# A change to a kernel

A Trainium2 kernel in Tile for eight cores. Each change is traced through the code before it is run; then its result is given, and at the end why.

## The inputs

From the reference program:

~~~python
D_MODEL = 1024
BATCH = 1
SEQ = 256
DEPTH = 2
D_FF = 2816
GDN_HEADS = 8
GDN_DK = 128
GDN_DV = 128
GDN_CONV = 4
CHUNK = 64
CNV_CH = 1024
CNV_K = 31
W_Q = GDN_HEADS * GDN_DK
W_K = GDN_HEADS * GDN_DK
W_V = GDN_HEADS * GDN_DV
W_Z = GDN_HEADS * GDN_DV
W_BETA = GDN_HEADS
W_A = GDN_HEADS
W_GLU = 2 * CNV_CH
W_GATE = 2 * D_MODEL
SPLITS = [int(s) for s in np.cumsum([W_Q + W_K + W_V, W_Z, W_BETA, W_A, W_GLU])]
P_IN = W_Q + W_K + W_V + W_Z + W_BETA + W_A + W_GLU + W_GATE
RMS_EPS = 1e-6
LN_EPS = 1e-5
kernel_name = "hybrid_gdn_conformer_macaron_sandwich"
_drawn_inputs = setup_float32
def setup_float32(seed: int = 0) -> dict:
    key = jax.random.key(0)
    ks = iter(jax.random.split(key, 40))
    def nrm(shape, scale):
        return jax.random.normal(next(ks), shape, jnp.float32) * scale
    def gain(shape):
        return 1.0 + 0.02 * jax.random.normal(next(ks), shape, jnp.float32)
    L = DEPTH
    inp = {}
    inp["x"] = nrm((BATCH, SEQ, D_MODEL), 1.0)
    inp["ffn1_norm_pre"] = gain((L, D_MODEL))
    inp["ffn1_norm_post"] = gain((L, D_MODEL))
    inp["ffn1_w_in"] = nrm((L, D_MODEL, 2 * D_FF), D_MODEL ** -0.5)
    inp["ffn1_w_out"] = nrm((L, D_FF, D_MODEL), D_FF ** -0.5)
    inp["mix_norm_pre"] = gain((L, D_MODEL))
    inp["mix_norm_post"] = gain((L, D_MODEL))
    inp["mix_w_in"] = nrm((L, D_MODEL, P_IN), D_MODEL ** -0.5)
    inp["gdn_conv_w"] = nrm((L, GDN_CONV, W_Q + W_K + W_V), GDN_CONV ** -0.5)
    inp["gdn_a_log"] = jnp.log(jax.random.uniform(next(ks), (L, GDN_HEADS), jnp.float32, 1.0, 16.0))
    dt = jnp.exp(jax.random.uniform(next(ks), (L, GDN_HEADS), jnp.float32, np.log(1e-3), np.log(1e-1)))
    inp["gdn_dt_bias"] = dt + jnp.log(-jnp.expm1(-dt))
    inp["gdn_norm_w"] = gain((L, GDN_DV))
    inp["gdn_w_o"] = nrm((L, GDN_HEADS * GDN_DV, D_MODEL), (GDN_HEADS * GDN_DV) ** -0.5)
    inp["cnv_pw1_b"] = nrm((L, W_GLU), 0.02)
    inp["cnv_dw_w"] = nrm((L, CNV_K, CNV_CH), CNV_K ** -0.5)
    inp["cnv_dw_b"] = nrm((L, CNV_CH), 0.02)
    inp["cnv_ln_g"] = gain((L, CNV_CH))
    inp["cnv_ln_b"] = nrm((L, CNV_CH), 0.02)
    inp["cnv_w_o"] = nrm((L, CNV_CH, D_MODEL), CNV_CH ** -0.5)
    inp["cnv_b_o"] = nrm((L, D_MODEL), 0.02)
    inp["mix_w_out"] = nrm((L, D_MODEL, D_MODEL), D_MODEL ** -0.5)
    inp["ffn2_norm_pre"] = gain((L, D_MODEL))
    inp["ffn2_norm_post"] = gain((L, D_MODEL))
    inp["ffn2_w_in"] = nrm((L, D_MODEL, 2 * D_FF), D_MODEL ** -0.5)
    inp["ffn2_w_out"] = nrm((L, D_FF, D_MODEL), D_FF ** -0.5)
    return inp
def setup_float32(seed=0):
    import zlib
    import numpy as np
    out = dict(_drawn_inputs(seed))
    spreads = {}
    factors = {'ffn1_norm_post': 3.46,
     'mix_norm_post': 2.728,
     'gdn_norm_w': 10.726,
     'cnv_pw1_b': 3.37,
     'cnv_ln_g': 24.252,
     'cnv_ln_b': 23.626,
     'ffn2_norm_pre': 4.155,
     'ffn2_norm_post': 16.931,
     'cnv_b_o': 17.458}
    for name, (base, spread) in spreads.items():
        noise = np.random.default_rng([zlib.crc32(name.encode()), seed]).standard_normal(out[name].shape)
        drawn = base * np.exp(spread * noise) if base else spread * noise
        out[name] = __import__('jax').numpy.asarray(drawn.astype(out[name].dtype))
    for name, factor in factors.items():
        out[name] = (out[name] * factor).astype(out[name].dtype)
    return out
def setup_inputs():
    return {k: jnp.asarray(v).astype(jnp.bfloat16) for k, v in setup_float32(0).items()}
~~~

## The kernel

This version passes the check below. Lines that stand in the diff are not repeated here, as marked.

~~~python
import concourse.bass as bass
from concourse import mybir
F32 = mybir.dt.float32
BF = mybir.dt.bfloat16
I32 = mybir.dt.int32
AF = mybir.ActivationFunctionType
ALU = mybir.AluOpType
CORES = ("core_a", "core_b", "hbm")
GROUPS = [list(range(8))]
L = 2
NT = 128
T8 = NT // 8
BIG = 1.0e30
SILU_SET = "silu_and_others"
EXP_SET = "natural_log_exp_and_others"
def input_shard_spec():
    return {
        "ffn1_w_out": (None, CORES, None),
        "ffn2_w_out": (None, CORES, None),
        "gdn_w_o": (None, None, CORES),
        "cnv_w_o": (None, None, CORES),
        "mix_w_out": (None, CORES, None),
        "cnv_dw_w": (None, None, CORES),
        "cnv_dw_b": (None, CORES),
        "cnv_ln_g": (None, CORES),
        "cnv_ln_b": (None, CORES),
        "cnv_b_o": (None, CORES),
        "gdn_a_log": (None, CORES),
        "gdn_dt_bias": (None, CORES),
    }
def kernel(tc, ins, outs):
    from contextlib import ExitStack
    with ExitStack() as es:
        K(tc, ins, outs, es).run()
class K:
    def __init__(self, tc, ins, outs, es):
        self.tc, self.nc, self.ins, self.out = tc, tc.nc, ins, outs[0]
        self.es = es
        self.cp = es.enter_context(tc.sbuf_pool(name="const", bufs=1))
        self.wk = es.enter_context(tc.sbuf_pool(name="work", bufs=2))
        self.w1 = es.enter_context(tc.sbuf_pool(name="work1", bufs=1))
# ... lines 42 to 52 stand in the diff
        return self.mm.tile(shape, dt, name=f"pmm_{self.n}", tag="pmm")
# ... lines 54 to 71 stand in the diff
            inc = cc.remote_dma_broadcast_einops(dst, src, remote_sem=recv, repeat=pattern, **kw)
            cc.wait_inc(recv, inc, acquire=[dst])
    def alltoall(self, dst, src, pattern, g, **kw):
        with self.tc.collective(replica_groups=GROUPS, shared_outs=[dst], sems=1, stream=f"s{g}") as cc:
            (recv,) = cc.sems
            inc = cc.remote_dma_broadcast_einops(dst, src, remote_sem=recv, rearrange=pattern, **kw)
            cc.wait_inc(recv, inc, acquire=[dst])
    def load_x(self):
        nc, ins = self.nc, self.ins
        self.xtok = []
        for g in range(2):
            t = self.const([128, 1024], BF, f"xtok{g}")
            nc.sync.dma_start(out=t[:], in_=ins["x"][0, g * NT:(g + 1) * NT, :])
            self.xtok.append(t)
        self.xown = self.const([2 * T8, 1024], BF, "xown")
        for g in range(2):
            nc.scalar.dma_start(out=self.xown[g * T8:(g + 1) * T8, :],
                                in_=ins["x"][0, bass.ds(self.pid_a * T8 + g * NT, T8), :])
    def load_vectors(self):
        nc, ins, gp = self.nc, self.ins, self.nc.gpsimd
        pid = self.pid_p
        r1 = self.const([96, 128], BF, "rows1")
        self.norm_names = ["ffn1_norm_pre", "ffn1_norm_post", "mix_norm_pre", "mix_norm_post",
                           "ffn2_norm_pre", "ffn2_norm_post"]
        for i, n in enumerate(self.norm_names):
            gp.dma_start(out=r1[i * 16:(i + 1) * 16, :], in_=ins[n][:, :].rearrange("l (m p) -> (l m) p", p=128))
        r2 = self.const([100, 128], BF, "rows2")
        for s in range(3):
            gp.dma_start(out=r2[s * 8:(s + 1) * 8, :],
                         in_=ins["gdn_conv_w"][:, :, bass.ds(pid * 128 + s * 1024, 128)].rearrange("l t n -> (l t) n"))
        gp.dma_start(out=r2[24:86, :], in_=ins["cnv_dw_w"][:, :, :].rearrange("l t n -> (l t) n"))
        self.r2_at = {}
        for i, n in enumerate(["cnv_dw_b", "cnv_ln_g", "cnv_ln_b", "cnv_b_o"]):
            gp.dma_start(out=r2[86 + 2 * i:88 + 2 * i, :], in_=ins[n][:, :])
            self.r2_at[n] = 86 + 2 * i
        for i, n in enumerate(["pw_a", "pw_g"]):
            gp.dma_start(out=r2[94 + 2 * i:96 + 2 * i, :], in_=ins["cnv_pw1_b"][:, bass.ds(pid * 128 + i * 1024, 128)])
            self.r2_at[n] = 94 + 2 * i
        gp.dma_start(out=r2[98:100, :], in_=ins["gdn_norm_w"][:, :])
        self.r2_at["gdn_norm_w"] = 98
        ad = self.const([128, 2, 2], BF, "adcol")
# ... lines 113 to 150 stand in the diff
        return w, wba, wo[0], wo[1], t
    def build_consts(self):
        nc, gp = self.nc, self.nc.gpsimd
        idf = self.const([128, 128], F32, "identf")
        gp.memset(idf[:], 0.0)
        gp.affine_select(idf[:], idf[:], pattern=[[-1, 128]], compare_op=ALU.not_equal, fill=1.0, base=0, channel_multiplier=1)
        self.idf = idf
        self.idb = self.const([128, 128], BF, "identb")
        gp.tensor_copy(self.idb[:], idf[:])
        self.ones_mean = self.const([128, 128], BF, "ones_mean")
        gp.memset(self.ones_mean[:], 1.0 / 1024)
        self.ones_col = self.const([128, 1], BF, "ones_col")
# ... lines 163 to 168 stand in the diff
        gp.memset(zb[:], 0.0)
        self.zb = zb
        self.big1 = self.const([128, 128], BF, "big1")
        gp.affine_select(self.big1[:], zb[:], pattern=[[-1, 128]], compare_op=ALU.is_gt, fill=BIG, base=0, channel_multiplier=1)
        self.big2 = self.const([128, 128], BF, "big2")
        gp.affine_select(self.big2[:], zb[:], pattern=[[1, 128]], compare_op=ALU.is_ge, fill=-BIG, base=0, channel_multiplier=-1)
        mk = self.const([128, 7, 128], BF, "masks")
        gp.memset(mk[:], 0.0)
        for i in range(7):
            b = 1 << i
            v = mk[:, i, :].rearrange("p (n h b) -> p n h b", h=2, b=b)[:, :, 0, :]
            gp.memset(v, 1.0)
            nb = 128 // (2 * b)
            gp.affine_select(v, v, pattern=[[-2 * b, nb], [0, b]], compare_op=ALU.is_ge, fill=0.0, base=-b, channel_multiplier=1)
            gp.affine_select(v, v, pattern=[[2 * b, nb], [0, b]], compare_op=ALU.is_ge, fill=0.0, base=2 * b - 1, channel_multiplier=-1)
        self.masks = mk
    def build_vectors(self):
        nc, v = self.nc, self.nc.vector
        p1 = self.psm([128, 96], BF)
        nc.tensor.transpose(p1[:], self.r1[:], self.idb[0:96, 0:96])
        c1 = self.const([128, 6, 2, 8], F32, "cols1")
        v.tensor_copy(c1[:].rearrange("p a b c -> p (a b c)"), p1[:])
        for i in (1, 5):
            v.tensor_scalar(c1[:, i], c1[:, i], 0.5, None, op0=ALU.mult)
        self.nw = {n: c1[:, i] for i, n in enumerate(self.norm_names)}
        p2 = self.psm([128, 100], BF)
        nc.tensor.transpose(p2[:], self.r2[:], self.idb[0:100, 0:100])
# ... lines 196 to 202 stand in the diff
            dq = self.const([128, 3, 4, 128], BF, f"dq{l}")
            for s in range(3):
# ... lines 205 to 236 stand in the diff
        for m in range(8):
            nc.tensor.transpose(p[:, m, :], xn[:, m * 128:(m + 1) * 128], self.idb[:])
        h = self.work([128, 8, 128], BF, f"xc{g}")
        w = self.nw["ffn1_norm_pre"][:, 0, :]
        v.tensor_tensor(h[:], p[:], w.unsqueeze(2).to_broadcast([128, 8, 128]), op=ALU.mult)
        return [h[:, m, :] for m in range(8)]
    def own_x(self):
        nc, v = self.nc, self.nc.vector
        p = self.psm([128, 8, 2 * T8], BF)
        for m in range(8):
            nc.tensor.transpose(p[:, m, :], self.xown[:, m * 128:(m + 1) * 128], self.idb[0:2 * T8, 0:2 * T8])
        self.x = []
        for g in range(2):
            t = self.const([128, 8, T8], F32, f"x{g}")
            v.tensor_copy(t[:], p[:, :, g * T8:(g + 1) * T8])
            self.x.append(t)
    def ffn(self, h, w, wo, g):
        nc, v = self.nc, self.nc.vector
        hid = self.work([128, 3, NT], BF, "hid")
        for j in range(3):
            p = self.pmm([128, 2, NT])
            for half in range(2):
# ... lines 259 to 267 stand in the diff
            for m4 in range(4):
                m = hm * 4 + m4
                for j in range(3):
                    n = 128 if j < 2 else 96
                    nc.tensor.matmul(p[:, m4, :], wo[0:n, j, m * 128:(m + 1) * 128], hid[0:n, j, :], start=(j == 0), stop=(j == 2))
            self.evac_send(snd, p, hm, 1.0)
        return snd
    def evac_send(self, snd, p, hm, scale):
        o = snd[:, :, hm * 4:hm * 4 + 4, :]
        i = p[:].rearrange("p m (s t) -> p s m t", s=8)
        if hm == 0:
            self.nc.scalar.activation(o, i, AF.Copy, scale=scale)
        else:
            self.nc.vector.tensor_scalar(o, i, scale, None, op0=ALU.mult)
    def boundary(self, snd, g, l, post, pre, lpre):
        nc, v = self.nc, self.nc.vector
        rx = self.work([128, 8, 8 * T8], BF, f"xc{g}")
        self.alltoall(rx[:], snd[:].rearrange("p s m t -> p s (m t)"), "R p S f -> S p R f", g)
        pf = self.psm([128, 8, T8])
        for r in range(8):
            nc.tensor.matmul(pf[:].rearrange("p m t -> p (m t)"), self.idb[:], rx[:, r, :], start=(r == 0), stop=(r == 7))
        sq = self.work([128, 8, T8], BF, f"sq{g}")
        nc.scalar.activation(sq[:], pf[:], AF.Square)
        fw = self.work([128, 8, T8], F32, f"fw{g}")
        v.tensor_tensor(fw[:], pf[:], self.nw[post][:, l, :].unsqueeze(2).to_broadcast([128, 8, T8]), op=ALU.mult)
        r = self.rms(sq, g)
        x = self.x[g]
        v.tensor_tensor(fw[:], fw[:], r[:].unsqueeze(1).to_broadcast([128, 8, T8]), op=ALU.mult)
        v.tensor_tensor(x[:], x[:], fw[:], op=ALU.add)
        if pre is None:
            return None
        sq = self.work([128, 8, T8], BF, f"sq{g}")
        nc.scalar.activation(sq[:], x[:], AF.Square)
        xw = self.work([128, 8, T8], F32, f"fw{g}")
        v.tensor_tensor(xw[:], x[:], self.nw[pre][:, lpre, :].unsqueeze(2).to_broadcast([128, 8, T8]), op=ALU.mult)
        r = self.rms(sq, g)
        h = self.work([128, 8, T8], BF, f"hs{g}")
        v.tensor_tensor(h[:], xw[:], r[:].unsqueeze(1).to_broadcast([128, 8, T8]), op=ALU.mult)
        ev = self.work([128, 8, 8 * T8], BF, f"xc{g}")
        self.gather(ev[:], h[:].rearrange("p m t -> p (m t)"), "R p f -> S p R f", g)
        e = ev[:].rearrange("p r (m t) -> p r m t", m=8)
        return [e[:, :, m, :] for m in range(8)]
    def rms(self, sq, g):
        nc, v = self.nc, self.nc.vector
# ... lines 312 to 320 stand in the diff
        self.nc.gpsimd.memset(cq[:, :, 0:3], 0.0)
        cg = self.work([128, 30 + 2 * NT], BF, "cg")
        self.nc.gpsimd.memset(cg[:, 0:30], 0.0)
        return dict(l=l, cq=cq, cg=cg)
    def mix_decay(self, st, h, wba, g):
        nc, v, l = self.nc, self.nc.vector, st["l"]
        p2 = self.psm([2, 128])
        for k in range(8):
            nc.tensor.matmul(p2[:], wba[:, k, :], h[k], start=(k == 0), stop=(k == 7))
        ba = self.work([2, 128], F32, f"ba{g}")
# ... lines 331 to 347 stand in the diff
        nc.tensor.matmul(pc[:, 1:2], self.onesf[:], gc[:], start=True, stop=True)
        gcol = self.work([128, 3], F32, f"gcol{g}")
        v.tensor_copy(gcol[:, 0:1], pc[:, 0:1])
        v.tensor_scalar(gcol[:, 1:2], pc[:, 0:1], -1.0, None, op0=ALU.mult)
        v.tensor_copy(gcol[:, 2:3], pc[:, 1:2])
        pg = self.psm([128, 2, 128])
        gb = gc[:].to_broadcast([128, 128])
        nc.tensor.matmul(pg[:, 0, :], gb, self.triu[:], start=True, stop=False)
        nc.tensor.matmul(pg[:, 0, :], self.idb[:], self.big1[:], start=False, stop=True)
        nc.tensor.matmul(pg[:, 1, :], gb, self.triu[:], start=True, stop=False)
        nc.tensor.matmul(pg[:, 1, :], self.idb[:], self.big2[:], start=False, stop=True)
        dec = self.work([128, 2, 128], BF, f"dec{g}")
        nc.scalar.activation(dec[:, 0, :], pg[:, 0, :], AF.Exp, bias=gcol[:, 0:1], scale=-1.0)
        nc.scalar.activation(dec[:, 1, :], pg[:, 1, :], AF.Exp, bias=gcol[:, 1:2], scale=1.0)
# ... lines 362 to 369 stand in the diff
    def mix_qkv(self, st, h, w, g):
        nc, v, l = self.nc, self.nc.vector, st["l"]
        p = self.pmm([128, 3, NT])
        for s in range(3):
            self.proj(p[:, s, :], w, s, h)
        cq = st["cq"]
        nc.scalar.activation(cq[:, 0:2, 3 + g * NT:3 + (g + 1) * NT], p[:, 0:2, :], AF.Copy)
        v.tensor_copy(cq[:, 2, 3 + g * NT:3 + (g + 1) * NT], p[:, 2, :])
        p = self.pmm([128, 3, NT])
        for s in range(3):
            for t in range(4):
# ... lines 381 to 399 stand in the diff
        hc = self.work([128, NT], F32, f"hc{g}")
        nc.scalar.activation(hc[:], pc[:], AF.Identity, bias=self.col("cnv_dw_b", l))
        pt = self.psm([128, NT])
        nc.tensor.transpose(pt[:], hc[:], self.idf[:])
        ht = self.work([128, NT], F32, f"ht{g}")
        st2 = self.work([128, 2], F32, f"lnst{g}")
        junk = self.work([128, NT], BF, f"lnj{g}")
        nc.scalar.activation(ht[:], pt[:], AF.Identity, accum_out=st2[:, 0:1])
        nc.scalar.activation(junk[:], pt[:], AF.Square, accum_out=st2[:, 1:2])
        sall = self.work([128, 8, 2], F32, f"lnall{g}")
        self.gather(sall[:], st2[:], "R p f -> S p R f", g)
        mv = self.work([128, 4], F32, f"lnmv{g}")
        v.tensor_reduce(mv[:, 0:2], sall[:].rearrange("p r f -> p f r"), axis=mybir.AxisListType.X, op=ALU.add)
        v.tensor_scalar(mv[:, 0:2], mv[:, 0:2], 1.0 / 1024, None, op0=ALU.mult)
# ... lines 414 to 427 stand in the diff
    def mix_gates(self, st, h, w, g):
        nc, v, l = self.nc, self.nc.vector, st["l"]
        p = self.pmm([128, 3, NT])
        self.proj(p[:, 0, :], w, 3, h)
# ... lines 432 to 448 stand in the diff
        pa = self.psm([128, 258])
        nc.tensor.matmul(pa[:, 256:257], sq[:, 0, :], self.ones_col[:], start=True, stop=True)
        nc.tensor.matmul(pa[:, 257:258], sq[:, 1, :], self.ones_col[:], start=True, stop=True)
# ... lines 452 to 461 stand in the diff
        v.tensor_tensor(Ao[:, 0, :], A[:], self.masks[:, 0, :], op=ALU.mult)
        pz = self.psm([128, 128])
        nc.tensor.matmul(pz[:], Ao[:, 0, :], self.idb[:], start=True, stop=True)
        T = self.work([128, 128], BF, f"T{g}")
        v.tensor_tensor(T[:], self.idb[:], Ao[:, 0, :], op=ALU.subtract)
        W = self.work([128, 128], BF, f"W{g}")
        v.tensor_tensor(W[:], self.idb[:], pz[:], op=ALU.subtract)
        v.tensor_tensor(Ao[:, 1:7, :], A[:].unsqueeze(1).to_broadcast([128, 6, 128]), self.masks[:, 1:7, :], op=ALU.mult)
        for i in range(1, 7):
            pz = self.psm([128, 128])
            nc.tensor.matmul(pz[:], Ao[:, i, :], W[:], start=True, stop=True)
            Y = self.work([128, 128], BF, f"Y{g}")
            v.tensor_tensor(Y[:], self.idb[:], pz[:], op=ALU.subtract)
            pw = self.psm([128, 2, 128])
            nc.tensor.matmul(pw[:, 0, :], T[:], Y[:], start=True, stop=True)
            if i < 6:
                nc.tensor.matmul(pw[:, 1, :], Y[:], T[:], start=True, stop=True)
            W = self.work([128, 128], BF, f"W{g}")
            nc.scalar.activation(W[:], pw[:, 0, :], AF.Copy)
# ... lines 481 to 488 stand in the diff
        qk = self.work([128, 128], BF, f"qk{g}")
        v.tensor_tensor(qk[:], pa[:, 128:256], dec[:, 1, :], op=ALU.mult)
        pt = self.psm([128, 2, 128], BF)
        nc.tensor.transpose(pt[:, 0, :], vv, self.idb[:])
        vb = self.work([128, 128], BF, f"vb{g}")
        if g == 0:
            nc.tensor.transpose(pt[:, 1, :], k, self.idb[:])
            kd = self.work([128, 128], BF, f"kd{g}")
            v.tensor_scalar(kd[:], pt[:, 1, :], eg[:, 1:2], None, op0=ALU.mult)
            st["kd"] = kd
        v.tensor_scalar(vb[:], pt[:, 0, :], cs[:, 1:2], None, op0=ALU.mult)
        st[g, "W"], st[g, "qk"], st[g, "vb"], st[g, "cs"] = W, qk, vb, cs
    def mix_out(self, st, g, wcv, wgd, wmo):
        nc, v, l = self.nc, self.nc.vector, st["l"]
        W, qk, vb, cs, qkv, eg = (st[g, n] for n in ("W", "qk", "vb", "cs", "qkv", "eg"))
        if g == 1:
            S = st["S"]
            pk = self.psm([128, 2, 128])
            nc.tensor.matmul(pk[:, 0, :], qkv[:, 1, :], S[:], start=True, stop=True)
            nc.tensor.matmul(pk[:, 1, :], qkv[:, 0, :], S[:], start=True, stop=True)
            rhs = self.work([128, 128], BF, "rhs1")
            v.scalar_tensor_tensor(rhs[:], pk[:, 0, :], cs[:, 2:3], vb[:], op0=ALU.mult, op1=ALU.add)
            qs = self.work([128, 128], F32, "qs")
            v.tensor_scalar(qs[:], pk[:, 1, :], eg[:, 0:1], None, op0=ALU.mult)
        else:
            rhs = vb
        pv = self.psm([128, 128])
        nc.tensor.matmul(pv[:], W[:], rhs[:], start=True, stop=True)
        vn = self.work([128, 128], BF, f"vn{g}")
        nc.scalar.activation(vn[:], pv[:], AF.Copy)
        if g == 0:
            pS = self.psm([128, 128])
            nc.tensor.matmul(pS[:], st["kd"][:], vn[:], start=True, stop=True)
            S = self.work([128, 128], BF, "S")
            v.tensor_copy(S[:], pS[:])
            st["S"] = S
        po = self.psm([128, 128])
        nc.tensor.matmul(po[:], qk[:], vn[:], start=True, stop=True)
        o = po
        if g == 1:
            o = self.work([128, 128], F32, "osum")
            v.tensor_tensor(o[:], po[:], qs[:], op=ALU.add)
# ... lines 531 to 539 stand in the diff
        nc.tensor.transpose(pt[:], oz[:], self.idb[:])
        oT = self.work([128, 128], BF, f"oT{g}")
        v.tensor_scalar(oT[:], pt[:], self.col("gdn_norm_w", l), None, op0=ALU.mult)
# ... lines 543 to 549 stand in the diff
        cb = self.work([128, NT], F32, f"cb{g}")
        v.scalar_tensor_tensor(cb[:], pb[:], self.col("cnv_b_o", l), ga[:, 1, :], op0=ALU.add, op1=ALU.mult)
        pa = self.psm([128, NT])
        for k in range(8):
            nc.tensor.matmul(pa[:], wgd[:, k, :], eo[:, k, :], start=(k == 0), stop=(k == 7))
        ca = self.work([128, NT], F32, f"ca{g}")
        v.tensor_tensor(ca[:], pa[:], ga[:, 0, :], op=ALU.mult)
        comb = self.work([128, NT], BF, f"comb{g}")
        v.tensor_tensor(comb[:], ca[:], cb[:], op=ALU.add)
        snd = self.work([128, 8, 8, T8], BF, "send")
        for hm in range(2):
            p = self.pmm([128, 4, NT])
# ... lines 562 to 568 stand in the diff
        xb = self.work([128, 8, T8], BF, f"xb{g}")
        v.tensor_copy(xb[:], self.x[g][:])
        p = self.psm([T8, 8, 128], BF)
        for m in range(8):
            nc.tensor.transpose(p[:, m, :], xb[:, m, :], self.idb[:])
        xo = self.work([T8, 1024], BF, f"xc{g}")
        v.tensor_copy(xo[:], p[:].rearrange("p m t -> p (m t)"))
        fo = self.xtok[g]
        self.gather(fo[:], xo[:], "R p f -> S (R p) f", g)
        nc.sync.dma_start(out=self.out[0, g * NT:(g + 1) * NT, :], in_=fo[:])
    def run(self):
        nc = self.nc
        self.pid_s = nc.sync.partition_id()
# ... lines 582 to 604 stand in the diff
                self.mix_qkv(st, h[g], wm, g)
# ... lines 606 to 615 stand in the diff
~~~

## The check

Each version is built for the chip and then run in the instruction-level simulator with its race detector on. The run must end, and the outputs must be finite and agree with the reference within bounds. A version can fail by a data race, a semaphore race, a deadlock, NaN or inf, wrong values, a read of memory that it has not written, or a refusal by the build. The simulator fills memory that was never written with NaN and refuses most reads of bytes that still belong to an earlier tile. Tile gives a tile its slot at its first write; tiles of one tag take their slots in the order in which the code first writes them, while other ready work may be reordered; a deadlock over slots is found when the kernel is built. The race detector takes semaphore waits and drains, with what follows from them, as order. Queue order serves between TensorE's matmuls and transposes, except in the row-tile case below; on another engine it does not order a compute instruction's write after an earlier compute instruction's read, whatever the distance. It also counts as data races, when nothing orders them, two engines on one PSUM bank and 32-partition quadrant, reads included; two matmuls from different row tiles of one tiling mode into one bank and quadrant; and two Pool instructions in which different Q7 cores both read or both write the same 16 partitions, the cores being counted from each operand's start partition. A wait on an engine's compute instruction covers its earlier compute instructions. Most reads of SBUF or PSUM bytes last written under another tensor's name are refused, padding included.

## Change 1, to the kernel above

~~~diff
--- before.py
+++ after.py
@@ -42,11 +42,11 @@
         self.mm = es.enter_context(tc.psum_pool(name="mm", bufs=4))
         self.sm = es.enter_context(tc.psum_pool(name="sm", bufs=4))
         self.n = 0
-    def const(self, shape, dt, name):
-        return self.cp.tile(shape, dt, name=name)
+    def const(self, shape, dt, name, tag=None):
+        return self.cp.tile(shape, dt, name=name, tag=tag or name)
     def work(self, shape, dt, tag):
         self.n += 1
-        two = tag[:-1] in ("W", "T", "Y") or tag in ("send", "silu", "hid", "h0", "cq", "cg")
+        two = tag[:-1] in ("W", "T", "Y") or tag in ("send", "gsil", "sig_e", "sig_s", "hid", "h0", "cq", "cg")
         return (self.wk if two else self.w1).tile(shape, dt, name=f"{tag}_{self.n}", tag=tag)
     def pmm(self, shape, dt=F32):
         self.n += 1
@@ -54,18 +54,19 @@
     def psm(self, shape, dt=F32):
         self.n += 1
         return self.sm.tile(shape, dt, name=f"psm_{self.n}", tag="psm")
-    def newton(self, x, shape, tag):
-        v = self.nc.vector
-        y = self.work(shape, F32, tag + "_y")
-        v.tensor_scalar(y[:].bitcast(I32), x[:].bitcast(I32), -0.5, float(0x5F3759DF), op0=ALU.mult, op1=ALU.add)
-        for i in range(2):
-            t = self.work(shape, F32, tag + "_t")
-            v.scalar_tensor_tensor(t[:], y[:], -0.5, y[:], op0=ALU.mult, op1=ALU.mult)
-            v.tensor_tensor(t[:], t[:], x[:], op=ALU.mult)
-            y2 = self.work(shape, F32, tag + f"_y{i}")
-            v.scalar_tensor_tensor(y2[:], t[:], 1.5, y[:], op0=ALU.add, op1=ALU.mult)
-            y = y2
+    def rsq(self, x, shape, tag, eps, scale=1.0):
+        a = self.work(shape, F32, tag + "_l")
+        self.nc.scalar.activation(a[:], x, AF.Ln, bias=eps, scale=scale)
+        y = self.work(shape, F32, tag + "_r")
+        self.nc.scalar.activation(y[:], a[:], AF.Exp, scale=-0.5)
         return y
+    def sigmoid(self, x, shape, tag, scale=-1.0, bias=0.0, dt=F32):
+        e = self.work(shape, F32, tag + "_e")
+        self.nc.scalar.activation(e[:], x, AF.Exp, bias=bias, scale=scale)
+        self.nc.scalar.activation(e[:], e[:], AF.Ln, bias=1.0)
+        r = self.work(shape, dt, tag + "_s")
+        self.nc.scalar.activation(r[:], e[:], AF.Exp, scale=-1.0)
+        return r
     def gather(self, dst, src, pattern, g, **kw):
         with self.tc.collective(replica_groups=GROUPS, shared_outs=[dst], sems=1, stream=f"s{g}") as cc:
             (recv,) = cc.sems
@@ -113,38 +114,45 @@
         gp.dma_start(out=ad[:, 0, :], in_=ins["gdn_a_log"][:, :].rearrange("l o -> o l").to_broadcast([128, 2]))
         gp.dma_start(out=ad[:, 1, :], in_=ins["gdn_dt_bias"][:, :].rearrange("l o -> o l").to_broadcast([128, 2]))
         self.r1, self.r2, self.ad = r1, r2, ad
-    def load_ffn(self, name, l):
+    def load_ffn(self, name, l, gate=None):
         nc, ins = self.nc, self.ins
-        w = self.const([128, 8 * 704 + 32], BF, f"w_{name}_{l}")
+        w = self.const([128, 8 * 704 + 32], BF, f"w_{name}_{l}", "w_ffn1" if name == "ffn1" else None)
         nc.gpsimd.memset(w[:, 8 * 704:], 0.0)
+        if gate is not None:
+            nc.gpsimd.tensor_copy(w[:, 0:1], gate)
         wv = w[:, 0:8 * 704].rearrange("p (k n) -> p k n", k=8)
         src = ins[name + "_w_in"][l].rearrange("(k p) n -> p k n", p=128)
-        for k in range(0, 8, 2):
+        for k in range(8):
             for h in range(2):
-                nc.sync.dma_start(out=wv[:, k:k + 2, h * 352:(h + 1) * 352],
-                                  in_=src[:, k:k + 2, bass.ds(self.pid_s * 352 + h * 2816, 352)])
-        o = self.const([128, 3, 1024], BF, f"wo_{name}_{l}")
+                nc.sync.dma_start(out=wv[:, k:k + 1, h * 352:(h + 1) * 352],
+                                  in_=src[:, k:k + 1, bass.ds(self.pid_s * 352 + h * 2816, 352)])
+        o = self.const([128, 3, 1024], BF, f"wo_{name}_{l}", "wo_ffn1" if name == "ffn1" else None)
         so = ins[name + "_w_out"][l]
         for j in range(3):
             n = 128 if j < 2 else 96
-            nc.sync.dma_start(out=o[0:n, j, :], in_=so[j * 128:j * 128 + n, :])
+            for c in range(0, 1024, 512):
+                nc.sync.dma_start(out=o[0:n, j, c:c + 512], in_=so[j * 128:j * 128 + n, c:c + 512])
         return w, o
-    def load_mix(self, l):
+    def load_mix(self, l, gate=None):
         nc, ins = self.nc, self.ins
         w = self.const([128, 8, 8, 128], BF, f"w_mix_{l}")
         src = ins["mix_w_in"][l].rearrange("(k p) n -> p k n", p=128)
         ba = self.const([128, 8, 16], BF, f"w_ba_{l}")
+        if gate is not None:
+            nc.gpsimd.tensor_copy(ba[:, 0, 0:1], gate)
         nc.sync.dma_start(out=ba[:], in_=src[:, :, 4096:4112])
         wba = self.const([128, 8, 2], BF, f"w_bas_{l}")
         nc.vector.tensor_copy(wba[:, :, 0:1], ba[:, :, bass.ds(self.pid_v, 1)])
         nc.vector.tensor_copy(wba[:, :, 1:2], ba[:, :, bass.ds(self.pid_v + 8, 1)])
         offs = [0, 1024, 2048, 3072, 4112, 5136, 6160, 7184]
         for s in (0, 1, 2, 4, 5, 3, 6, 7):
-            nc.sync.dma_start(out=w[:, s], in_=src[:, :, bass.ds(self.pid_s * 128 + offs[s], 128)])
+            for k in range(0, 8, 4):
+                nc.sync.dma_start(out=w[:, s, k:k + 4], in_=src[:, k:k + 4, bass.ds(self.pid_s * 128 + offs[s], 128)])
         wo = []
         for n in ("cnv_w_o", "gdn_w_o"):
             t = self.const([128, 8, 128], BF, f"{n}_{l}")
-            nc.sync.dma_start(out=t[:], in_=ins[n][l].rearrange("(k p) n -> p k n", p=128))
+            for k in range(0, 8, 4):
+                nc.sync.dma_start(out=t[:, k:k + 4], in_=ins[n][l].rearrange("(k p) n -> p k n", p=128)[:, k:k + 4])
             wo.append(t)
         t = self.const([128, 1024], BF, f"mix_w_out_{l}")
         nc.sync.dma_start(out=t[:], in_=ins["mix_w_out"][l])
@@ -163,6 +171,10 @@
         gp.memset(self.ones_col[:], 1.0)
         self.onesf = self.const([128, 128], F32, "onesf")
         gp.memset(self.onesf[:], 1.0)
+        self.eps6 = self.const([128, 1], F32, "eps6")
+        gp.memset(self.eps6[:], 1e-6)
+        self.eps5 = self.const([128, 1], F32, "eps5")
+        gp.memset(self.eps5[:], 1e-5)
         self.triu = self.const([128, 128], F32, "triu")
         gp.affine_select(self.triu[:], self.onesf[:], pattern=[[1, 128]], compare_op=ALU.is_ge, fill=0.0, base=0, channel_multiplier=-1)
         zb = self.const([128, 128], BF, "zb")
@@ -196,7 +208,8 @@
         c2 = self.const([128, 100], F32, "cols2")
         v.tensor_copy(c2[:], p2[:])
         self.c2 = c2
-        v.tensor_scalar(c2[:, 96:98], c2[:, 96:98], 0.5, None, op0=ALU.mult)
+        self.c2n = self.const([128, 100], F32, "cols2n")
+        v.tensor_scalar(self.c2n[:], c2[:], -1.0, None, op0=ALU.mult)
         self.dq, self.dc = [], []
         cq = c2[:, 0:24].rearrange("p (s l t) -> p s l t", s=3, l=2)
         for l in range(L):
@@ -205,32 +218,30 @@
                 v.tensor_tensor(dq[:, s], self.idf[:].unsqueeze(1).to_broadcast([128, 4, 128]),
                                 cq[:, s, l, :].unsqueeze(2).to_broadcast([128, 4, 128]), op=ALU.mult)
             dc = self.const([128, 31, 128], BF, f"dc{l}")
-            v.scalar_tensor_tensor(dc[:], self.idf[:].unsqueeze(1).to_broadcast([128, 31, 128]), 0.5,
-                                   c2[:, 24 + 31 * l:55 + 31 * l].unsqueeze(2).to_broadcast([128, 31, 128]),
-                                   op0=ALU.mult, op1=ALU.mult)
+            v.tensor_tensor(dc[:], self.idf[:].unsqueeze(1).to_broadcast([128, 31, 128]),
+                            c2[:, 24 + 31 * l:55 + 31 * l].unsqueeze(2).to_broadcast([128, 31, 128]), op=ALU.mult)
             self.dq.append(dq)
             self.dc.append(dc)
         adf = self.const([128, 2, 2], F32, "adf")
         v.tensor_copy(adf[:], self.ad[:])
         self.dtb = adf[:, 1, :]
-        nc.scalar.preload_act_table_set(EXP_SET)
         ea = self.const([128, 2], F32, "nega")
         nc.scalar.activation(ea[:], adf[:, 0, :], AF.Exp)
         v.tensor_scalar(ea[:], ea[:], -1.0, None, op0=ALU.mult)
         self.nega = ea
-        nc.scalar.preload_act_table_set(SILU_SET)
     def col(self, name, l):
         a = self.r2_at[name] + l
         return self.c2[:, a:a + 1]
+    def ncol(self, name, l):
+        a = self.r2_at[name] + l
+        return self.c2n[:, a:a + 1]
     def first(self, g):
         nc, v = self.nc, self.nc.vector
         xt = self.xtok[g]
         junk = self.work([128, 1024], BF, f"xc{g}")
         ss = self.work([128, 1], F32, "ss0")
         nc.scalar.activation(junk[:], xt[:], AF.Square, accum_out=ss[:])
-        xe = self.work([128, 1], F32, "xe0")
-        v.tensor_scalar(xe[:], ss[:], 1.0 / 1024, 1e-6, op0=ALU.mult, op1=ALU.add)
-        r = self.newton(xe, [128, 1], "n0")
+        r = self.rsq(ss[:], [128, 1], "n0", self.eps6[:], 1.0 / 1024)
         xn = self.work([128, 1024], BF, "xn")
         v.tensor_scalar(xn[:], xt[:], r[:], None, op0=ALU.mult)
         p = self.pmm([128, 8, 128], BF)
@@ -259,9 +270,11 @@
                 for k in range(8):
                     c = k * 704 + half * 352 + j * 128
                     nc.tensor.matmul(p[:, half, :], w[:, c:c + 128], h[k], start=(k == 0), stop=(k == 7))
-            s = self.work([128, NT], BF, "silu")
-            nc.scalar.activation(s[:], p[:, 0, :], AF.Silu)
-            v.tensor_tensor(hid[:, j, :], s[:], p[:, 1, :], op=ALU.mult)
+            gs = self.work([128, NT], F32, "gsil")
+            sg = self.sigmoid(p[:, 0, :], [128, NT], "sig")
+            nc.vector.tensor_copy(gs[:], p[:, 0, :])
+            v.tensor_tensor(gs[:], gs[:], p[:, 1, :], op=ALU.mult)
+            v.tensor_tensor(hid[:, j, :], sg[:], gs[:], op=ALU.mult)
         snd = self.work([128, 8, 8, T8], BF, "send")
         for hm in range(2):
             p = self.pmm([128, 4, NT])
@@ -312,9 +325,7 @@
         ps = self.psm([128, T8])
         for m in range(8):
             nc.tensor.matmul(ps[:], self.ones_mean[:], sq[:, m, :], start=(m == 0), stop=(m == 7))
-        xe = self.work([128, T8], F32, f"xe{g}")
-        v.tensor_scalar(xe[:], ps[:], 1e-6, None, op0=ALU.add)
-        return self.newton(xe, [128, T8], f"nb{g}")
+        return self.rsq(ps[:], [128, T8], f"nb{g}", self.eps6[:])
     def mix_alloc(self, l):
         v = self.nc.vector
         cq = self.work([128, 3, 3 + 2 * NT], BF, "cq")
@@ -331,17 +342,17 @@
         v.tensor_copy(ba[:], p2[:])
         p = self.psm([128, 2])
         nc.tensor.transpose(p[:], ba[:], self.idf[0:2, 0:2])
-        y = self.work([128, 4], F32, f"dy{g}")
-        v.tensor_scalar(y[:, 0:1], p[:, 1:2], self.dtb[:, l:l + 1], None, op0=ALU.add)
-        v.scalar_tensor_tensor(y[:, 1:2], y[:, 0:1], -1.0, y[:, 0:1], op0=ALU.mult, op1=ALU.min)
-        beta = self.work([128, 1], F32, f"beta{g}")
-        nc.scalar.activation(beta[:], p[:, 0:1], AF.Tanh, scale=0.5)
-        v.tensor_scalar(beta[:], beta[:], 0.5, 0.5, op0=ALU.mult, op1=ALU.add)
-        nc.scalar.preload_act_table_set(EXP_SET)
-        nc.scalar.activation(y[:, 2:3], y[:, 1:2], AF.Exp)
-        nc.scalar.activation(y[:, 3:4], y[:, 2:3], AF.Ln, bias=1.0)
+        y = self.work([128, 2, 2], F32, f"dy{g}")
+        lb = self.work([128, 2], F32, f"lb{g}")
+        v.tensor_scalar(y[:, 0, 1:2], p[:, 1:2], self.dtb[:, l:l + 1], None, op0=ALU.add)
+        v.scalar_tensor_tensor(y[:, 1, 1:2], y[:, 0, 1:2], -1.0, y[:, 0, 1:2], op0=ALU.mult, op1=ALU.min)
+        v.tensor_scalar(y[:, 1, 0:1], p[:, 0:1], -1.0, None, op0=ALU.mult)
+        nc.scalar.activation(lb[:], y[:, 1, :], AF.Exp)
+        nc.scalar.activation(lb[:], lb[:], AF.Ln, bias=1.0)
+        nlb = self.work([128, 1], F32, f"nlb{g}")
+        v.tensor_scalar(nlb[:], lb[:, 0:1], -1.0, None, op0=ALU.mult)
         gc = self.work([128, 1], F32, f"gc{g}")
-        v.scalar_tensor_tensor(gc[:], y[:, 0:1], 0.0, y[:, 3:4], op0=ALU.max, op1=ALU.add)
+        v.scalar_tensor_tensor(gc[:], y[:, 0, 1:2], 0.0, lb[:, 1:2], op0=ALU.max, op1=ALU.add)
         v.tensor_scalar(gc[:], gc[:], self.nega[:, l:l + 1], None, op0=ALU.mult)
         pc = self.psm([128, 2])
         nc.tensor.matmul(pc[:, 0:1], self.triu[:], gc[:], start=True, stop=True)
@@ -362,8 +373,7 @@
         eg = self.work([128, 2], F32, f"eg{g}")
         nc.scalar.activation(eg[:, 0:1], gcol[:, 0:1], AF.Exp)
         nc.scalar.activation(eg[:, 1:2], gcol[:, 1:2], AF.Exp, bias=gcol[:, 2:3])
-        nc.scalar.preload_act_table_set(SILU_SET)
-        st[g, "beta"], st[g, "dec"], st[g, "eg"] = beta, dec, eg
+        st[g, "nlb"], st[g, "dec"], st[g, "eg"] = nlb, dec, eg
     def proj(self, p, w, s, h):
         for k in range(8):
             self.nc.tensor.matmul(p, w[:, s, k, :], h[k], start=(k == 0), stop=(k == 7))
@@ -381,19 +391,17 @@
                 nc.tensor.matmul(p[:, s, :], self.dq[l][:, s, t, :], cq[:, s, g * NT + t:g * NT + t + NT],
                                  start=(t == 0), stop=(t == 3))
         qkv = self.work([128, 3, NT], BF, f"qkv{g}")
-        nc.scalar.activation(qkv[:], p[:], AF.Silu)
+        sg = self.sigmoid(p[:], [128, 3, NT], "qsig")
+        v.tensor_tensor(qkv[:], p[:], sg[:], op=ALU.mult)
         st[g, "qkv"] = qkv
     def mix_glu(self, st, h, w, g):
         nc, v, l = self.nc, self.nc.vector, st["l"]
         p = self.pmm([128, 2, NT])
         self.proj(p[:, 1, :], w, 5, h)
         self.proj(p[:, 0, :], w, 4, h)
-        th = self.work([128, NT], F32, f"th{g}")
-        nc.scalar.activation(th[:], p[:, 1, :], AF.Tanh, bias=self.col("pw_g", l), scale=0.5)
-        u = self.work([128, NT], F32, f"u{g}")
-        nc.scalar.activation(u[:], p[:, 0, :], AF.Identity, bias=self.col("pw_a", l))
+        sg = self.sigmoid(p[:, 1, :], [128, NT], "gsig", bias=self.ncol("pw_g", l))
         cg = st["cg"]
-        v.scalar_tensor_tensor(cg[:, 30 + g * NT:30 + (g + 1) * NT], th[:], 1.0, u[:], op0=ALU.add, op1=ALU.mult)
+        v.scalar_tensor_tensor(cg[:, 30 + g * NT:30 + (g + 1) * NT], p[:, 0, :], self.col("pw_a", l), sg[:], op0=ALU.add, op1=ALU.mult)
         pc = self.psm([128, NT])
         for t in range(31):
             nc.tensor.matmul(pc[:], self.dc[l][:, t, :], cg[:, g * NT + t:g * NT + t + NT], start=(t == 0), stop=(t == 30))
@@ -414,14 +422,17 @@
         v.tensor_tensor(mv[:, 2:3], mv[:, 0:1], mv[:, 0:1], op=ALU.mult)
         xe = self.work([128, 1], F32, f"lnxe{g}")
         v.tensor_tensor(xe[:], mv[:, 1:2], mv[:, 2:3], op=ALU.subtract)
-        v.tensor_scalar(xe[:], xe[:], 0.0, 1e-5, op0=ALU.max, op1=ALU.add)
-        r = self.newton(xe, [128, 1], f"ln{g}")
+        v.tensor_scalar(xe[:], xe[:], 0.0, None, op0=ALU.max)
+        r = self.rsq(xe[:], [128, 1], f"ln{g}", self.eps5[:])
         yt = self.work([128, NT], BF, f"yt{g}")
         v.tensor_scalar(yt[:], ht[:], mv[:, 0:1], r[:], op0=ALU.subtract, op1=ALU.mult)
         pt = self.psm([128, NT], BF)
         nc.tensor.transpose(pt[:], yt[:], self.idb[:])
         cs = self.work([128, NT], BF, f"cs{g}")
-        nc.scalar.activation(cs[:], pt[:], AF.Silu, bias=self.col("cnv_ln_b", l), scale=self.col("cnv_ln_g", l))
+        sg = self.sigmoid(pt[:], [128, NT], "lsig", scale=self.ncol("cnv_ln_g", l), bias=self.ncol("cnv_ln_b", l))
+        ya = self.work([128, NT], F32, f"lny{g}")
+        v.tensor_scalar(ya[:], pt[:], self.col("cnv_ln_g", l), self.col("cnv_ln_b", l), op0=ALU.mult, op1=ALU.add)
+        v.tensor_tensor(cs[:], ya[:], sg[:], op=ALU.mult)
         ec = self.work([128, 8, NT], BF, f"ec{g}")
         self.gather(ec[:], cs[:], "R p f -> S p R f", g)
         st[g, "ec"] = ec
@@ -432,17 +443,18 @@
         self.proj(p[:, 1, :], w, 6, h)
         self.proj(p[:, 2, :], w, 7, h)
         zt = self.work([128, NT], BF, f"zt{g}")
-        nc.scalar.activation(zt[:], p[:, 0, :], AF.Silu)
+        sg = self.sigmoid(p[:], [128, 3, NT], "zsig", dt=F32)
+        v.tensor_tensor(zt[:], p[:, 0, :], sg[:, 0, :], op=ALU.mult)
         pz = self.psm([128, NT], BF)
         nc.tensor.transpose(pz[:], zt[:], self.idb[:])
         z = self.work([128, NT], BF, f"z{g}")
         v.tensor_copy(z[:], pz[:])
         ga = self.work([128, 2, NT], F32, f"ga{g}")
-        nc.scalar.activation(ga[:], p[:, 1:3, :], AF.Tanh, scale=0.5)
+        nc.gpsimd.tensor_copy(ga[:], sg[:, 1:3, :])
         st[g, "z"], st[g, "ga"] = z, ga
     def mix_solve(self, st, g):
         nc, v = self.nc, self.nc.vector
-        qkv, beta, dec, eg = (st[g, n] for n in ("qkv", "beta", "dec", "eg"))
+        qkv, nlb, dec, eg = (st[g, n] for n in ("qkv", "nlb", "dec", "eg"))
         q, k, vv = qkv[:, 0, :], qkv[:, 1, :], qkv[:, 2, :]
         sq = self.work([128, 2, NT], BF, f"qsq{g}")
         v.tensor_tensor(sq[:], qkv[:, 0:2, :], qkv[:, 0:2, :], op=ALU.mult)
@@ -452,10 +464,9 @@
         nc.tensor.matmul(pa[:, 0:128], k, k, start=True, stop=True)
         nc.tensor.matmul(pa[:, 128:256], k, q, start=True, stop=True)
         cs = self.work([128, 6], F32, f"gcs{g}")
-        ks = self.work([128, 1], F32, f"gks{g}")
-        v.tensor_scalar(ks[:], pa[:, 257:258], 1e-6, None, op0=ALU.add)
-        v.reciprocal(cs[:, 0:1], ks[:])
-        v.tensor_tensor(cs[:, 0:1], cs[:, 0:1], beta[:], op=ALU.mult)
+        lk = self.work([128, 1], F32, f"lk{g}")
+        nc.scalar.activation(lk[:], pa[:, 257:258], AF.Ln, bias=self.eps6[:])
+        nc.scalar.activation(cs[:, 0:1], lk[:], AF.Exp, bias=nlb[:], scale=-1.0)
         A = self.work([128, 128], BF, f"A{g}")
         v.scalar_tensor_tensor(A[:], pa[:, 0:128], cs[:, 0:1], dec[:, 0, :], op0=ALU.mult, op1=ALU.mult)
         Ao = self.work([128, 7, 128], BF, f"Ao{g}")
@@ -481,8 +492,7 @@
             if i < 6:
                 T = self.work([128, 128], BF, f"T{g}")
                 v.tensor_copy(T[:], pw[:, 1, :])
-        rk = self.newton(ks, [128, 1], f"rk{g}")
-        v.tensor_tensor(cs[:, 1:2], rk[:], beta[:], op=ALU.mult)
+        nc.scalar.activation(cs[:, 1:2], lk[:], AF.Exp, bias=nlb[:], scale=-0.5)
         v.tensor_tensor(cs[:, 2:3], cs[:, 0:1], eg[:, 0:1], op=ALU.mult)
         v.tensor_scalar(cs[:, 2:3], cs[:, 2:3], -1.0, None, op0=ALU.mult)
         v.tensor_scalar(cs[:, 3:4], pa[:, 256:257], 1e-6, 128.0 * 1e-6, op0=ALU.add, op1=ALU.mult)
@@ -531,9 +541,7 @@
         junk = self.work([128, 128], BF, f"oj{g}")
         so = self.work([128, 1], F32, f"so{g}")
         nc.scalar.activation(junk[:], o[:], AF.Square, accum_out=so[:])
-        xe = self.work([128, 1], F32, f"oxe{g}")
-        v.scalar_tensor_tensor(xe[:], so[:], 1.0 / 128, cs[:, 3:4], op0=ALU.mult, op1=ALU.add)
-        r = self.newton(xe, [128, 1], f"on{g}")
+        r = self.rsq(so[:], [128, 1], f"on{g}", cs[:, 3:4], 1.0 / 128)
         oz = self.work([128, 128], BF, f"oz{g}")
         v.scalar_tensor_tensor(oz[:], o[:], r[:], st[g, "z"][:], op0=ALU.mult, op1=ALU.mult)
         pt = self.psm([128, 128], BF)
@@ -543,7 +551,6 @@
         eo = self.work([128, 8, NT], BF, f"eo{g}")
         self.gather(eo[:], oT[:], "R p f -> S p R f", g)
         ga, ec = st[g, "ga"], st[g, "ec"]
-        v.tensor_scalar(ga[:], ga[:], 1.0, None, op0=ALU.add)
         pb = self.psm([128, NT])
         for k in range(8):
             nc.tensor.matmul(pb[:], wcv[:, k, :], ec[:, k, :], start=(k == 0), stop=(k == 7))
@@ -562,7 +569,7 @@
             for m4 in range(4):
                 m = hm * 4 + m4
                 nc.tensor.matmul(p[:, m4, :], wmo[:, m * 128:(m + 1) * 128], comb[:], start=True, stop=True)
-            self.evac_send(snd, p, hm, 0.5)
+            self.evac_send(snd, p, hm, 1.0)
         return snd
     def finish(self, g):
         nc, v = self.nc, self.nc.vector
@@ -582,23 +589,22 @@
         self.pid_a = nc.scalar.partition_id()
         self.pid_p = nc.gpsimd.partition_id()
         self.pid_v = nc.vector.partition_id()
+        nc.scalar.preload_act_table_set(EXP_SET)
         self.load_x()
         self.load_vectors()
         self.build_consts()
-        W = []
-        for l in range(L):
-            f1 = self.load_ffn("ffn1", l)
-            if l == 0:
-                self.build_vectors()
-            mx = self.load_mix(l)
-            f2 = self.load_ffn("ffn2", l)
-            W.append((f1, mx, f2))
+        f1 = self.load_ffn("ffn1", 0)
+        self.build_vectors()
+        mx = self.load_mix(0)
         h = [self.first(g) for g in range(2)]
         self.own_x()
         for l in range(L):
-            (w1, wo1), (wm, wba, wcv, wgd, wmo), (w2, wo2) = W[l]
+            last = l == L - 1
+            w1, wo1 = f1
             snd = [self.ffn(h[g], w1, wo1, g) for g in range(2)]
             h = [self.boundary(snd[g], g, l, "ffn1_norm_post", "mix_norm_pre", l) for g in range(2)]
+            w2, wo2 = self.load_ffn("ffn2", l, gate=h[0][0][:, 0, 0:1])
+            wm, wba, wcv, wgd, wmo = mx
             st = self.mix_alloc(l)
             for g in range(2):
                 self.mix_decay(st, h[g], wba, g)
@@ -606,10 +612,15 @@
                 self.mix_glu(st, h[g], wm, g)
                 self.mix_solve(st, g)
                 self.mix_gates(st, h[g], wm, g)
-            snd = [self.mix_out(st, g, wcv, wgd, wmo) for g in range(2)]
+            snd = [None, None]
+            for g in range(2):
+                snd[g] = self.mix_out(st, g, wcv, wgd, wmo)
+                if g == 0 and not last:
+                    f1 = self.load_ffn("ffn1", l + 1, gate=snd[0][:, 0, 0, 0:1])
             h = [self.boundary(snd[g], g, l, "mix_norm_post", "ffn2_norm_pre", l) for g in range(2)]
+            if not last:
+                mx = self.load_mix(l + 1, gate=h[0][0][:, 0, 0:1])
             snd = [self.ffn(h[g], w2, wo2, g) for g in range(2)]
-            last = l == L - 1
             h = [self.boundary(snd[g], g, l, "ffn2_norm_post", None if last else "ffn1_norm_pre", l + 1) for g in range(2)]
         for g in range(2):
             self.finish(g)
~~~

### Trace

1. Hunks, in order.
- `const` takes an optional tag. The two-buffer list drops `silu` and gains `gsil`, `sig_e`, `sig_s`.
- `newton` becomes `rsq` (Ln, then Exp at -0.5). A new `sigmoid` does Exp, in-place Ln with bias 1, then Exp at -1.
- `load_ffn` and `load_mix` get an optional gate and smaller DMAs. ffn1 weights of both layers share tags `w_ffn1` and `wo_ffn1`.
- New constants `eps6`, `eps5` and `c2n`. The 0.5 factors leave `c2`, `dc` and the `mix_out` evacuation.
- `first`, `rms`, the layer norm and the `mix_out` norm use `rsq`.
- SiLU and the gates use `sigmoid`; beta becomes the logarithm `nlb`.
- `run` loads layer 1 later, gated by `h[0]` or `snd[0]`, and preloads `EXP_SET` once.

2. Shared weight tags. The const pool has bufs=1, so the layer-1 `w_ffn1` tile needs the layer-0 tile released. Its first write is `memset(w[:, 8 * 704:], 0.0)`, called after `mix_out` for g=0, and all layer-0 ffn1 matmuls precede that in the code. None of them depends on the new tile, so there is no cycle. Is every byte that is read rewritten under the new name? The DMAs cover k=0..7 and h=0,1 in 352-column pieces, which is 0..5631, and the memset covers 5632..5663. The furthest matmul read is k=7, half=1, j=2: c = 4928+352+256 = 5536, ending at 5664, exactly the tile's end. For `o`, j=2 writes 96 rows and `wo[0:n, j, ...]` reads 96. This closes.

3. Gates. `h[0][0]` is `e[:, :, 0, :]`, shape [128,8,16], so `[:, 0, 0:1]` is [128,1]. `snd[0][:, 0, 0, 0:1]` is [128,1], and so is `ba[:, 0, 0:1]`. All are SBUF bf16, legal for GpSimd. The copy lands in column 0, then the DMA for k=0, h=0 overwrites it; Tile tracks that write-after-write. `h[0]` lives in `xc0`; its next holder is written after the gate read in code order, so the slot waits for that reader. No wait points backwards.

4. Space. Sharing ffn1 saves 11328 + 6144 = 17472 bytes per partition. The larger growth is gsil/sig_e/sig_s (3072), qsig (3072), zsig (3072), gsig and lsig (2048), lny (1024) and c2n (400), about 12.7 KB, with `th`, `u`, `silu` and the newton tiles removed. The growth is below the saving.

5. `rsq` operands. `ss[:]`, `ps[:]`, `xe[:]` and `so[:]` are SBUF or PSUM inputs on ScalarE, which reads both. The biases are [128,1] fp32; `eps6` and `eps5` are set in `build_consts` before `first` is called. For the output norm the bias is `cs[:, 3:4]`, written in `mix_solve` as (sum of q squares + 1e-6)*128e-6, and scale 1/128 reproduces the removed `xe`. The Ln arguments are positive. This closes.

6. Beta and the decay. `y[:, 1, 0:1]` is -b and `y[:, 1, 1:2]` is -|a|. Exp and Ln(1+.) read only `y[:, 1, :]`, both of whose columns are written; `y[:, 0, 0:1]` is neither written nor read. `nlb` is the log of sigmoid(b). Then exp(-lk + nlb) = beta/ks and exp(-0.5 lk + nlb) = beta/sqrt(ks). These match the old values.

7. Factors of one half. Formerly `dc` held 0.5 with (tanh+1)*u; now `sg` is the whole sigmoid and `dc` has no half. The `ga` gates were tanh+1 with 0.5 at the evacuation; now they are sigmoids with 1.0. `pw_g` lost its half and `ncol` gives the negative bias, so exp(-(x+b)) is right. `lsig` has scale -g and bias -b, also right. `c2n` is formed in `build_vectors`, after `c2` is copied, so it is written before use.

8. PSUM readers. In `ffn`, ScalarE reads `p[:, 0, :]` and VectorE copies it; Tile orders two engines on one bank. Each VectorE instruction has one PSUM tensor input: `gs` is in SBUF, as are `sg` and `ya`. `ga` is copied by GpSimd from SBUF `sg`. No illegal operand appears.

9. Slots. `qsig_e`, `zsig_e` and their partners have one slot for g=0 and g=1. The g=1 first write waits for readers from g=0 that do not wait on g=1. `sig_e` and `sig_s` rotate over two slots for j=0,1,2, and each slot's readers finish in the same trip. No cycle.

10. Range of the first Exp in `sigmoid`: can `AF.Exp` with scale -1 pass fp32's maximum, whose logarithm is about 88.7? The former Silu and Tanh had no such intermediate in the code. For ffn1, q/k/v, z and the gates, normalised inputs and weights of scale 1024^-0.5 give a spread near 1. For ffn2, `ffn2_norm_pre` is multiplied by 4.155, so six deviations is about 25. Those are safe.

11. The layer norm is different. `cnv_ln_g` is a gain near 1 multiplied by 24.252, while `yt` is normalised to spread 1 over 1024 channels. The line is `sigmoid(pt[:], ..., scale=self.ncol("cnv_ln_g", l), bias=self.ncol("cnv_ln_b", l))`, so the exponent is about -24.25*yt - b with b near 0.47 in spread. It exceeds 88.7 where yt is below about -3.66. There are 256*1024*2 = 524288 such elements over two layers, and a normal tail of about 1.3e-4 gives some 65. The spread of depthwise weight norms between channels makes the tail heavier. Such elements are practically certain.

12. What follows there: `e` is fp32 and becomes +inf. Ln(inf + 1) should be inf, Exp(-inf) is 0 by the Trainium skill's ScalarE page on special values, and `ya` times 0 is 0, close to the true SiLU. So the final output could still be finite and right. But `lsig_e` holds an infinity on the way, with no clamp between `pt` and the first Exp.

13. Weighing. Tags, gates, shapes, factors and PSUM use all close. The one fault met is the overflow of the first Exp in the layer-norm SiLU, on every schedule and already likely in layer 0. It comes before any output comparison. The remaining doubt is whether an intermediate infinity that resolves to zero stops the run. The forecast is a non-finite value on the way.

Verdict before the run: it produces NaN or inf (chance of passing: 23 in 100).

### Result

The version produced NaN or inf.

~~~text
concourse.bass_interp.WorkerFailure: Worker process crashed during simulation: 2 (exit code 1), 3 (exit code 1)
Worker 2 raised bass_rust.NonfiniteError: dt.bfloat16@psm_112_870_set:[[128, 128], [1, 128]]_acted has 9 nonfinite elements, 0.054931640625%
(The other workers' errors are in this exception's `raised`, and on stderr.)
~~~

## Trying a fix

Steps 11 and 12 found it. Worker 2's `psm_112_870` is bfloat16 and [128, 128]; the only printed activation that reads such a PSUM tile is the `lsig` Exp on `pt`. Its 9 nonfinite elements of 16384 are the quoted 0.0549%. Worker 3's own error is not printed.

~~~diff
--- before.py
+++ after.py
@@ -430,7 +430,8 @@
         nc.tensor.transpose(pt[:], yt[:], self.idb[:])
         cs = self.work([128, NT], BF, f"cs{g}")
-        sg = self.sigmoid(pt[:], [128, NT], "lsig", scale=self.ncol("cnv_ln_g", l), bias=self.ncol("cnv_ln_b", l))
         ya = self.work([128, NT], F32, f"lny{g}")
         v.tensor_scalar(ya[:], pt[:], self.col("cnv_ln_g", l), self.col("cnv_ln_b", l), op0=ALU.mult, op1=ALU.add)
+        v.tensor_scalar(ya[:], ya[:], -40.0, None, op0=ALU.max)
+        sg = self.sigmoid(ya[:], [128, NT], "lsig")
         v.tensor_tensor(cs[:], ya[:], sg[:], op=ALU.mult)
         ec = self.work([128, 8, NT], BF, f"ec{g}")
~~~

With `ya` at least -40, the first Exp is at most about 2.4e17, so Ln and the second Exp stay finite. Below -40 the true SiLU is under 2e-16 in size, and the clamped product is as small, so the output does not change visibly. No tile is added, and `pt` keeps one reader. The other `sigmoid` inputs stay within about 25 by step 10. What remains is a race or value fault hidden behind this stop. Chance of passing: 80 in 100.

The patched version passed the check.

The pass bears out the cause: no stop or other failure appeared once `ya` was held at -40 or above; the patched version was not run on a chip. This cures the overflow, adds no wait of its own beyond data order, and gives up only exact values below -40. One forecast phrase needs correction: "`pt` keeps one reader" is false, as it had two before and has one after the patch. The other `sigmoid` calls stay unclamped.

## Why change 1 failed

The deciding rule is that a nonfinite activation result stops the run, even where later operations would make it finite. It comes from the message and from the stop before any output comparison. Before the change these lines used one `AF.Silu` with the same scale and bias, so no separate exponential was written out as a result of its own.

By the Trainium skill's ScalarE page, Exp(-inf) is 0. Ln of +inf is taken here as +inf, which was not run; `ya` times 0 is then 0. On a chip nothing printed shows harm; only the checker objects.

The trace in hindsight. The forecast was right. Step 11 decided it: its estimate of some 65 elements over all tiles is about 2 for one 128 by 128 tile on a normal tail, and the 9 in the message agree with the heavier tail that the step mentions. Step 12's "Ln(inf + 1) should be inf" remains an assumption, since the run stopped before that Ln could matter. The result settles step 13's open doubt: an infinite intermediate does stop the run.

To carry over. When a built-in function is rewritten as steps that write out an Exp of their own, work out that exponent from the input's real scale, here the layer-norm gain of about 24, and bound it where it can pass about 88.7, because an infinity on the way fails this check even if the final value would be finite.
